# A change to a kernel

A Trainium2 kernel in Tile. Each change is traced through the code before it is run; then its result is given, and at the end why.

## The inputs

From the reference program:

~~~python
D_MODEL = 1024
BATCH = 1
SEQ = 256
DEPTH = 2
GRID_W = 64
CTX_LEN = 256
ATTN_HEADS = 4
ATTN_HEAD_DIM = 64
ATTN_V_DIM = 2 * ATTN_HEAD_DIM
ATTN_WIDTH = ATTN_HEADS * ATTN_V_DIM
QK_WIDTH = ATTN_HEADS * 2 * ATTN_HEAD_DIM
POOL_WINDOWS = (2, 4, 8, 16)
POOL_WIDTH = D_MODEL // 4
POOL_GROUP = POOL_WIDTH // len(POOL_WINDOWS)
CONV_WIDTH = D_MODEL // 4
CONV_KERNEL = 31
CONV_PAD = CONV_KERNEL // 2
MIX_WIDTH = ATTN_WIDTH + POOL_WIDTH + CONV_WIDTH
IN_WIDTH = 2 * QK_WIDTH + ATTN_WIDTH + POOL_WIDTH + 2 * CONV_WIDTH
SPLITS = (QK_WIDTH, 2 * QK_WIDTH, 2 * QK_WIDTH + ATTN_WIDTH,
          2 * QK_WIDTH + ATTN_WIDTH + POOL_WIDTH,
          2 * QK_WIDTH + ATTN_WIDTH + POOL_WIDTH + CONV_WIDTH)
FFN_HIDDEN = ((8 * D_MODEL + 3 * 256 - 1) // (3 * 256)) * 256
ROPE_THETA = 10000.0
EPS = 1e-6
BLOCK_Q = 128
HEAD_DIM = 64
MLA_HEADS = D_MODEL // 2 // HEAD_DIM
MLA_NOPE = 64
MLA_ROPE = 32
MLA_QK = MLA_NOPE + MLA_ROPE
MLA_V = HEAD_DIM
Q_BLOCK = 128
def setup_inputs(seed=0):
    out = dict(first_inputs(seed))
    for name, value in second_inputs(seed + 1).items():
        if name != "x":
            out[name + "_2"] = value
    return out
def setup_inputs(seed=0):
    import zlib
    import numpy as np
    out = dict(_drawn_inputs(seed))
    spreads = {}
    factors = {'norm1_g': 6.968,
     'q_norm_g': 8.0,
     'k_norm_g': 8.0,
     'lambda_q1': 4.4,
     'lambda_k1': 7.047,
     'subln_g': 7.154,
     'pool_scale': 8.0,
     'conv_dw_b': 8.0,
     'conv_ln_g': 8.0,
     'conv_ln_b': 8.0,
     'norm2_g': 5.604,
     'attn_norm_2': 6.51,
     'g_cq_2': 8.0,
     'g_ckv_2': 8.0,
     'g_mla_q_2': 8.0,
     'g_mla_k_2': 8.0,
     'g_dil_q_2': 8.0,
     'g_dil_k_2': 8.0,
     'ffn_norm_2': 2.938,
     'conv_b_2': 6.028,
     'lambda_q2': 8.0}
    for name, (base, spread) in spreads.items():
        noise = np.random.default_rng([zlib.crc32(name.encode()), seed]).standard_normal(out[name].shape)
        drawn = base * np.exp(spread * noise) if base else spread * noise
        out[name] = __import__('jax').numpy.asarray(drawn.astype(out[name].dtype))
    for name, factor in factors.items():
        out[name] = (out[name] * factor).astype(out[name].dtype)
    return out
~~~

## The kernel

This version passes the check below. Parts that the changes do not touch are left out, as marked.

~~~python
import math
from contextlib import ExitStack, nullcontext
import numpy as np
import concourse.bass as bass
import concourse.tile as tile
from concourse import mybir
F32 = mybir.dt.float32
F32R = mybir.dt.float32r
BF16 = mybir.dt.bfloat16
I32 = mybir.dt.int32
AF = mybir.ActivationFunctionType
ALU = mybir.AluOpType
AX = mybir.AxisListType
PSUM = mybir.MemoryType.PSUM if hasattr(mybir, "MemoryType") else bass.MemoryType.PSUM
DRAM = bass.MemoryType.DRAM
P = 128
D = 1024
KD = D // P
SEQ = 256
DEPTH = 2
GRID_W = 64
H1, HD = 4, 64
FF = 2816
NF = FF // P
EPS = 1e-6
CONV_K = 31
CPAD = CONV_K // 2
MH, MQK, MNOPE, MROPE = 8, 96, 64, 32
QL, KVL = 384, 256
DH = 8
THETA = 10000.0
MAGIC = float(0x5F3759DF)
RND = float(1.5 * 2 ** 23)
NEG = -1.0e30
LAG = 2
TAPS = 1.4
C_ID, C_COS, C_SIN, C_INVF, C_SELC, C_SELB, NCONST = 0, 128, 256, 384, 400, 402, 402 + 256
def _bucket(rel):
    nb, n = 16, np.abs(rel)
    max_exact = nb // 2
    large = max_exact + (
        np.log(np.maximum(n, 1).astype(np.float32) / np.float32(max_exact)) / np.float32(math.log(1024 / max_exact))
        * np.float32(nb - max_exact)
    ).astype(np.int32)
    large = np.minimum(large, nb - 1)
    return (rel > 0).astype(np.int32) * nb + np.where(n < max_exact, n, large)
# ... lines 47 to 81 left out
class _Kernel:
    def __init__(self, ctx, tc, io, out):
# ... lines 84 to 87 left out
        pool = lambda name, bufs, **kw: ctx.enter_context(tc.tile_pool(name=name, bufs=bufs, **kw))
# ... lines 89 to 104 left out
    def nm(self, s):
        self.n += 1
        return f"{s}{self.n}"
    def A8(self, shape, dt=F32):
        return self.big.tile(shape, dt, tag="A8", name=self.nm("a8_"))
    def S4(self, shape, dt=F32):
        return self.s4.tile(shape, dt, tag="S4", name=self.nm("s4_"))
    def S2(self, shape, dt=F32):
        return self.s2.tile(shape, dt, tag="S2", name=self.nm("s2_"))
    def sm(self, n, dt=F32):
        assert n <= 32
        t = self.small.tile([P, 32], dt, tag="sm", name=self.nm("sm_"))
        return t[:, :n]
    def bank(self, pool="aux"):
        return getattr(self, pool).tile([P, 512], F32, tag=pool, name=self.nm(f"{pool}_"))
    def dma(self, dst, src):
        last = self.last
        with self.tc.issue_after(last) if last is not None else nullcontext():
            i = self.nc.sync.dma_start(dst, src)
        self.last = getattr(i, "ins", i)
    def mm(self, o, lhsT, rhs, start=True, stop=True):
        self.nc.tensor.matmul(o, lhsT, rhs, start=start, stop=stop)
    def rstd(self, ss, n, inv_d):
        g = self.nc.gpsimd
        v, y = self.sm(n), self.sm(n)
        g.tensor_scalar(v, ss, float(inv_d), EPS, op0=ALU.mult, op1=ALU.add)
        g.tensor_tensor(y, v, self.mhalf[:, :n], op=ALU.pow)
        return y
    def rstd8(self, ss, n, inv_d, extra=1.0):
        v_ = self.nc.vector
        v, y, a = self.sm(n), self.sm(n), self.sm(n)
        v_.tensor_scalar(v, ss, float(inv_d), EPS, op0=ALU.mult, op1=ALU.add)
        v_.tensor_scalar(y.bitcast(I32), v.bitcast(I32), -0.5, MAGIC, op0=ALU.mult, op1=ALU.add)
        for it in range(3):
            v_.scalar_tensor_tensor(a, y, -0.5, y, op0=ALU.mult, op1=ALU.mult)
            v_.tensor_mul(a, a, v)
            v_.scalar_tensor_tensor(y, a, 1.5, y, op0=ALU.add, op1=ALU.mult)
        if extra != 1.0:
            v_.tensor_scalar(y, y, float(extra), None, op0=ALU.mult)
        return y
    def pop(self, n=1):
        for _ in range(min(n, len(self.later))):
            self.later.pop(0)()
    def flush(self):
        self.pop(len(self.later))
    def load(self, view, a, b):
        n = a * b
        raw = self.wraw.tile([P, 1024], F32, tag="raw", name=self.nm("raw_"))
        self.dma(raw[:, :n].rearrange("p (a b) -> p a b", a=a), view)
        return raw
    def piece(self, view, a, b):
        nc = self.nc
        n = a * b
        raw = self.load(view, a, b)
        hl = self.whl.tile([P, 2, 1024], F32R, tag="hl", name=self.nm("hl_"))
        nc.scalar.copy(hl[:, 0, :n], raw[:, :n])
        nc.vector.tensor_sub(hl[:, 1, :n], raw[:, :n], hl[:, 0, :n].bitcast(F32))
        hi = hl[:, 0, :n].rearrange("p (a b) -> p a b", a=a)
        lo = hl[:, 1, :n].rearrange("p (a b) -> p a b", a=a)
        return hi, lo
    def wview(self, w, k0, nk, c0, c1):
        return w[k0 * P:(k0 + nk) * P, c0:c1].rearrange("(k p) c -> p k c", p=P)
    def dense(self, stat, nk, w, c0, c1, toks, evac, splits=None, kpp=None, early=False):
        n = c1 - c0
        splits = splits or [(0, n)]
        kpp = kpp or max(1, 1024 // n)
        banks = {(t, j): self.bank("acc") for t in toks for j in range(len(splits))}
        for k0 in range(0, nk, kpp):
            kn = min(kpp, nk - k0)
            hi, lo = self.piece(self.wview(w, k0, kn, c0, c1), kn, n)
            for t in toks:
                for kk in range(kn):
                    k = k0 + kk
                    for j, (s0, s1) in enumerate(splits):
                        o = banks[t, j][:, :s1 - s0]
                        self.mm(o, stat(0, k, t), hi[:, kk, s0:s1], start=(k == 0), stop=False)
                        self.mm(o, stat(0, k, t), lo[:, kk, s0:s1], start=False, stop=False)
                        self.mm(o, stat(1, k, t), hi[:, kk, s0:s1], start=False, stop=(k == nk - 1))
                if early and k0 == 0:
                    self.flush()
                if k0 + kn == nk:
                    for j, (s0, s1) in enumerate(splits):
                        evac(t, j, banks[t, j][:, :s1 - s0])
            if k0 + kn < nk:
                self.pop(-(-len(self.later) * kpp // (nk - k0 - kn)))
            yield
    def transpose4(self, srcs, rows=P):
        b = self.bank()
        for j, s in enumerate(srcs):
            self.nc.tensor.transpose(b[:rows, j * P:(j + 1) * P], s, self.ident)
        return b[:rows, :len(srcs) * P].rearrange("p (j t) -> p j t", t=P)
    def setup(self):
        nc, io = self.nc, self.io
        km = self.cst.tile([P, NCONST], F32, tag="km", name="km")
# ... lines 199 to 208 left out
        self.mean_w = self.cst.tile([P, P], F32, tag="mean_w", name="mean_w")
        nc.gpsimd.memset(self.mean_w, 1.0 / 256.0)
        self.mean_c = self.mean_w[:, 0:1]
        self.ones = self.cst.tile([P, P], F32, tag="ones", name="ones")
        nc.gpsimd.memset(self.ones, 1.0)
        self.mhalf = self.cst.tile([P, 32], F32, tag="mhalf", name="mhalf")
# ... lines 215 to 222 left out
        self.cs = self.cst.tile([P, KD, 4], F32R, tag="cs", name="cs")
        self.csf = self.cst.tile([P, KD, 2], F32, tag="csf", name="csf")
# ... lines 225 to 228 left out
    def columns(self, items, tag):
        nc = self.nc
        n = max(r + ap.shape[0] for r, ap, _ in items)
        rows = self.setp.tile([n, P], F32, tag=f"rows{tag[:3]}", name=self.nm("rows"))
# ... lines 233 to 236 left out
        def turn():
            b = self.bank()
            nc.tensor.transpose(b[:, :n], rows, self.ident[:n, :n])
            cols = self.lay.tile([P, n], F32, tag=tag, name=self.nm(tag))
            nc.vector.tensor_copy(cols, b[:, :n])
            return cols
        return turn
    def ada_bias(self, l, part, dst):
        self.dma(dst, self.io["b_mod"][l:l + 1, part * D:(part + 1) * D].partition_broadcast(P))
# ... lines 246 to 275 left out
    def ada_sums(self, l, part, streams):
        accs = {s: self.S4([P, D]) for s in streams}
        for k in range(KD):
            raw = self.load(self.wview(self.io["w_mod"][l], k, 1, part * D, (part + 1) * D), 1, D)
            for s in streams:
                c = self.csf[:, k, s:s + 1]
                if k == 0:
                    self.nc.vector.tensor_scalar(accs[s], raw, c, None, op0=ALU.mult)
                else:
                    self.nc.vector.scalar_tensor_tensor(accs[s], raw, c, accs[s], op0=ALU.mult, op1=ALU.add)
            yield
        self._accs = accs
    def rows_to_cols(self, dst, bcol):
        rows, sel = self._rows
        for n in range(2):
            b = self.bank()
            for j in range(4):
                self.mm(b[:, 2 * j:2 * j + 2], rows[n][:, j * P:(j + 1) * P], sel)
            self.nc.vector.tensor_tensor(
                dst[:, 4 * n:4 * n + 4, :], b[:, 0:8].rearrange("p (k s) -> p k s", s=2),
                bcol[:, 4 * n:4 * n + 4].unsqueeze(2).to_broadcast([P, 4, 2]), op=ALU.add)
    def sums_to_cols(self, dst, bcol):
        for s, acc in self._accs.items():
            b = self.bank()
            for j in range(KD):
                self.mm(b[:, j:j + 1], acc[:, j * P:(j + 1) * P], self.ones[:, 0:1])
            self.nc.vector.tensor_add(dst[:, :, s], b[:, 0:KD], bcol)
    def rows_to_gates(self, gates):
        rows, _ = self._rows
        for n in range(2):
            for s, g in enumerate(gates):
                b = self.bank()
                self.mm(b, self.selb[s], rows[n])
                self.nc.vector.tensor_add(g[:, n * 512:(n + 1) * 512], g[:, n * 512:(n + 1) * 512], b)
    def sums_to_gates(self, gates):
        for s, acc in self._accs.items():
            for n in range(2):
                b = self.bank()
                self.mm(b, self.ones, acc[:, n * 512:(n + 1) * 512])
                self.nc.vector.tensor_add(
                    gates[s][:, n * 512:(n + 1) * 512], gates[s][:, n * 512:(n + 1) * 512], b)
    def gate(self, l, part, slot):
        g = self.gatep.tile([P, D], F32, tag=f"gate{slot}", name=self.nm("gate"), bufs=1)
        self.ada_bias(l, part, g)
        return g
    def mean_square(self, x, keep=False):
        ss, v, y = self.sm(2), self.sm(1), self.sm(1)
        if keep:
            y = self.lay.tile([P, 1], F32, tag=self.nm("rs"), name=self.nm("rs"))
        g = self.nc.gpsimd
        for h in range(2):
            junk = self.junkp.tile([P, 512], BF16, tag="junk", name=self.nm("jk"))
            self.nc.scalar.activation(
                junk, x[:, h * 512:(h + 1) * 512], AF.Square, scale=D ** -0.5, accum_out=ss[:, h:h + 1])
        g.tensor_scalar(v, ss[:, 0:1], ss[:, 1:2], EPS, op0=ALU.add, op1=ALU.add)
        g.tensor_tensor(y, v, self.mhalf[:, :1], op=ALU.pow)
        return y
    def parts(self, T):
        if T > 256:
            return [self.A8([P, 4, T], F32R) for _ in range(2)]
        t = self.A8([P, 2, 4, T], F32R)
        return [t[:, 0], t[:, 1]]
    def norm_out(self, T):
        if T <= 256:
            ts = [self.A8([P, 2, 4, T], F32R) for _ in range(2)]
            return [[t[:, 0], t[:, 1]] for t in ts]
        return [[self.A8([P, 4, T], F32R) for _ in range(2)] for _ in range(2)]
    def norm_front(self, x):
        xs, r = self.S4([P, D]), self.mean_square(x)
        for h in range(2):
            cs = slice(h * 512, (h + 1) * 512)
            self.nc.vector.tensor_scalar(xs[:, cs], x[:, cs], r, None, op0=ALU.mult)
        return xs
# ... lines 349 to 371 left out
    def norm_T(self, res, toks, G, S, out, scaled=True):
        for t in toks:
            self.norm_back(self.norm_front(res(t)) if scaled else res(t), t, G, S, out)
    def norm_step(self, res, G, S, out):
        def done(t):
            xs = self.norm_front(res(t))
            self.later.append(lambda: self.norm_back(xs, t, G, S, out))
        return done
    def ffn_pair(self, hT, T, w, fp, act, split=False):
# ... lines 381 to 388 left out
        def products(dst, h, hi, lo, c0, c1):
            for j in range(2):
                o = dst[j][:, c0:c1]
                for kk in range(4):
                    wh, wl = hi[:, kk, j * P:(j + 1) * P], lo[:, kk, j * P:(j + 1) * P]
                    self.mm(o, wh, hT[0][h][:, kk, c0:c1], start=(h == 0 and kk == 0), stop=False)
                    self.mm(o, wh, hT[1][h][:, kk, c0:c1], start=False, stop=False)
                    self.mm(o, wl, hT[0][h][:, kk, c0:c1], start=False, stop=(h == 1 and kk == 3))
        held = []
        for dst, off in ((g, 0), (u, FF)):
            for h in range(2):
                c0 = off + fp * 256
                hi, lo = self.piece(self.wview(w, 4 * h, 4, c0, c0 + 256), 4, 256)
                if split:
                    products(dst, h, hi, lo, 0, 256)
                    held.append((dst, h, hi, lo))
                    self.flush()
                else:
                    products(dst, h, hi, lo, 0, T)
# ... lines 408 to 413 left out
    def glu(self, T):
        nc = self.nc
        def act(f, g, u, hi, lo):
            th = self.S2([P, T])
            nc.scalar.activation(th, g, AF.Tanh, scale=0.5)
            nc.vector.scalar_tensor_tensor(th, th, 1.0, g, op0=ALU.add, op1=ALU.mult)
            nc.vector.scalar_tensor_tensor(th, th, 0.5, u, op0=ALU.mult, op1=ALU.mult)
            nc.scalar.copy(hi, th)
            nc.vector.tensor_sub(lo, th, hi.bitcast(F32))
        return act
# ... lines 424 to 441 left out
    def ffn_narrow(self, hT, w1, w2, act, evac, done=None):
        acc = [[self.bank("acc") for _ in range(2)] for _ in range(2)]
        def second(fps, hids):
# ... lines 445 to 448 left out
            for t in range(2):
                for n in range(2):
# ... lines 451 to 457 left out
                    if fps[-1] == NF // 2 - 1:
                        evac(t, n, acc[t][n])
                        self.flush()
                if done is not None and fps[-1] == NF // 2 - 1:
                    done(t)
        hids, last = {}, NF // 2 - 1
        for fp in range(NF // 2):
            yield from self.ffn_pair(hT, 256, w1, fp, act)
            hids[fp] = self._hid
            if 0 < fp < last:
# ... lines 468 to 472 left out
    def ffn_wide(self, hT, w1, w2, act, evac, done):
        def second(acc, fps, hids, n, first, last):
            ps = [self.piece(self.wview(w2, 2 * fp, 2, n * 512, (n + 1) * 512), 2, 512) for fp in fps]
            for t in range(4):
# ... lines 477 to 484 left out
                if last:
                    evac(t, n, acc[t])
                    self.flush()
                    if n == 1 and fps[-1] == NF // 2 - 1:
                        done(t)
        for fps in (range(0, 6), range(6, 11)):
            hids, prev = {}, None
            acc = [self.bank("acc") for _ in range(4)]
            for fp in fps:
                yield from self.ffn_pair(hT, 512, w1, fp, act, split=(fp == 0))
                hids[fp] = self._hid
                if prev is not None:
# ... lines 497 to 508 left out
    def setup1(self, l):
# ... lines 510 to 528 left out
        lay = lambda shape, tag: self.lay.tile(
            shape, F32, tag=tag if len(shape) == 4 and shape[1] == 2 or tag == "poolw" else f"{tag}{l}", name=f"{tag}{l}")
        gb = self.setp.tile([P, 6, HD], F32, tag="gb", name=self.nm("gb"))
# ... lines 532 to 538 left out
        S = _Space()
# ... lines 540 to 565 left out
    def modulation(self, S, l, which, gname):
        lay = lambda tag: self.lay.tile([P, 2, KD], F32, tag=f"{tag}{l}{which}", name=f"{tag}{l}{which}")
        G, Sv = lay("G"), lay("S")
        for s in range(2):
            self.nc.vector.scalar_tensor_tensor(
                G[:, s, :], S.mod[:, 2 * which + 1, :, s], 1.0, S.cols[:, S.at[gname]:S.at[gname] + KD],
                op0=ALU.add, op1=ALU.mult)
            self.nc.vector.tensor_copy(Sv[:, s, :], S.mod[:, 2 * which, :, s])
        return (lambda t: G[:, t // 2, :]), (lambda t: Sv[:, t // 2, :])
    def start(self):
# ... lines 576 to 584 left out
        G = self.lay.tile([P, 2, KD], F32, tag="G00", name="G00")
        Sv = self.lay.tile([P, 2, KD], F32, tag="S00", name="S00")
# ... lines 587 to 614 left out
        def turn():
            for t in range(4):
                x = res[t // 2][:, t % 2, :]
                nc.vector.tensor_scalar(x, x, self.mean_square(x), None, op0=ALU.mult)
                for h in range(2):
                    b = self.transpose4([x[:, (4 * h + j) * P:(4 * h + j + 1) * P] for j in range(4)])
                    dst = xT[h][:, :, t * P:(t + 1) * P]
                    if h == 0:
                        nc.vector.tensor_copy(dst, b)
                    else:
                        nc.scalar.copy(dst, b)
# ... lines 626 to 645 left out
        S = self.setup1(0)
# ... lines 647 to 656 left out
    def qk_chunk(self, S, which, stat, w_in, toks, dstT, rq, gname):
# ... lines 658 to 661 left out
        def evac(t, j, b):
            nc.scalar.copy(s[:, t, :], b)
            sq = self.S2([P, 512])
            nc.scalar.activation(sq, b, AF.Square)
            nc.vector.tensor_reduce(ssq[:, t * 8:(t + 1) * 8], sq.rearrange("p (g d) -> p g d", d=HD), AX.X, ALU.add)
        def rope(t):
            sv = s[:, t, :].rearrange("p (g d) -> p g d", d=HD)
            tmp = self.S2([P, 8, HD])
            s4 = sv.rearrange("p g (i e) -> p g i e", e=2)
            t4 = tmp.rearrange("p g (i e) -> p g i e", e=2)
            B4 = S.ropeB[:, which, t, :].rearrange("p (i e) -> p i e", e=2)
            for e in range(2):
                nc.vector.tensor_mul(
                    t4[:, :, :, e], s4[:, :, :, 1 - e], B4[:, :, e].unsqueeze(1).to_broadcast([P, 8, 32]))
            nc.vector.tensor_mul(sv, sv, S.ropeA[:, which, t, :].unsqueeze(1).to_broadcast([P, 8, HD]))
            nc.vector.tensor_add(sv, sv, tmp)
        def finish(t):
            if t < 2:
                rope(t)
            if which == 1:
                sv = s[:, t, :].rearrange("p (g d) -> p g d", d=HD)
                nc.vector.tensor_mul(
                    sv, sv, self.rk[:, t * 8:(t + 1) * 8].unsqueeze(2).to_broadcast([P, 8, HD]))
        def turn(t):
            b2 = self.transpose4([s[:, t, j * P:(j + 1) * P] for j in range(4)])
            d = dstT[:, :, t * P:(t + 1) * P]
            if t < 2:
                nc.scalar.copy(d, b2)
            else:
                nc.scalar.activation(d, b2, AF.Identity, scale=S.col(gname))
        c0 = which * 512
        yield from self.dense(stat, KD, w_in, c0, c0 + 512, toks, evac)
        r = self.rstd8(ssq[:, :8 * nt], 8 * nt, 1.0 / HD, HD ** -0.5 if which == 0 else 1.0)
        if which == 0:
# ... lines 696 to 701 left out
    def out_proj(self, mstat, w, T, evac, done, first=4):
        k1, k2 = first, 4 - first
        nt = T // P
        toks = range(nt)
        def mms(o, t, k, hi, lo, start, stop):
            self.mm(o, mstat(0, k, t), hi, start=start, stop=False)
            self.mm(o, mstat(0, k, t), lo, start=False, stop=False)
            self.mm(o, mstat(1, k, t), hi, start=False, stop=stop)
        if nt == 2:
            acc = [[self.bank("acc") for _ in range(2)] for _ in toks]
            cs = [slice(0, 512), slice(512, 1024)]
            for k in range(k1, k1 + 4):
                hi, lo = self.piece(self.wview(w, k, 1, 0, D), 1, D)
                for t in toks:
                    for n in range(2):
                        mms(acc[t][n], t, k, hi[:, 0, cs[n]], lo[:, 0, cs[n]], k == k1, False)
                yield
            ps = [self.piece(self.wview(w, k, 1, 0, D), 1, D) for k in range(k2, k2 + 4)]
            for t in toks:
                for n in range(2):
                    for k in range(4):
                        mms(acc[t][n], t, k2 + k, ps[k][0][:, 0, cs[n]], ps[k][1][:, 0, cs[n]], False, k == 3)
                    evac(t, n, acc[t][n])
                self.flush()
                done(t)
            return
        for n in range(2):
            acc = [self.bank("acc") for _ in toks]
            load = lambda k: self.piece(self.wview(w, k, 2, n * 512, (n + 1) * 512), 2, 512)
            if n == 0:
                for k0 in (k1, k1 + 2):
                    hi, lo = load(k0)
                    for t in toks:
                        for j in range(2):
                            mms(acc[t], t, k0 + j, hi[:, j, :], lo[:, j, :], k0 + j == k1, False)
                    yield
            ks = (k2, k2 + 2) if n == 0 else (k1, k1 + 2, k2, k2 + 2)
            ps = [load(k0) for k0 in ks]
            for t in toks:
                for i, k0 in enumerate(ks):
                    for j in range(2):
                        mms(acc[t], t, k0 + j, ps[i][0][:, j, :], ps[i][1][:, j, :],
                            n == 1 and i == 0 and j == 0, i == len(ks) - 1 and j == 1)
                evac(t, n, acc[t])
                self.flush()
                if n == 1:
                    done(t)
    def layer1(self, l, S, xin, hT):
# ... lines 750 to 753 left out
        TQ = len(q_toks) * P
# ... lines 755 to 758 left out
        if l > 0:
            conv = self.conv_proj(hT, w_in, TQ, len(streams))
            next(conv)
            self.flush()
            for _ in conv:
                pass
# ... lines 765 to 769 left out
        rq = self.lay.tile([P, 4, 8], F32, tag=f"rq{l}", name=f"rq{l}")
        def main():
            yield from self.qk_chunk(S, 0, stat, w_in, q_toks, qT, rq, "q_norm_g")
            yield from self.qk_chunk(S, 1, stat, w_in, kv_toks, kT, rq, "k_norm_g")
            yield from self.pool_mix(S, stat, w_in, q_toks, band, mB)
            v.append(self.A8([P, 4, 512]))
            yield from self.dense(
                stat, KD, w_in, 1024, 1536, kv_toks, lambda t, j, b: nc.scalar.copy(v[0][:, t, :], b))
        v = []
        self.weave(main(), self.conv_mix(S, TQ, len(streams), mB), TAPS)
        self.flush()
        v = v[0]
        mA = self.parts(TQ)
        mstat = lambda hl, k, t: (mA if k < 4 else mB)[hl][:, k % 4, t * P:(t + 1) * P]
        res = {}
        def add(gts):
            def evac(t, n, b):
                cs = slice(n * 512, (n + 1) * 512)
                tmp = self.S2([P, 512])
                nc.vector.tensor_mul(tmp, b, gts[t // 2][:, cs])
                r = res[t // 2][:, t % 2, cs]
                nc.vector.tensor_add(r, r, tmp)
            return evac
        hT2 = None
        if not last:
            gates = [self.gate(l, 2, s) for s in streams]
            def side():
                yield from self.ada_rows_parts(l, 2)
                self.rows_to_gates(gates)
                for p, d in ((3, 2), (4, 3)):
                    yield from self.ada_rows_parts(l, p)
                    self.rows_to_cols(S.mod[:, d], S.part(p))
            rf = lambda t: res[t // 2][:, t % 2, :]
            out = self.out_proj(mstat, io["w_out"][l], TQ, add(gates), lambda t: done(t))
            def side_all():
                yield from side()
                for _ in range(2):
                    next(out)
                    yield
            self.weave(self.diff_attention(S, qT, kT, v, rq, q_toks, mA, LAG), side_all(), 26 / 17)
            for s, name in enumerate(("x", "ctx")):
                res[s] = self.reload(name)
# ... lines 812 to 817 left out
            def side2():
# ... lines 819 to 822 left out
                nxt.append(self.setup1(l + 1))
                yield from self.ada_sums(l, 5, streams)
                self.sums_to_gates(g2)
                nx = nxt[0]
                nx.rest()
                yield from self.setup2()
                self.gate_next = self.gate(l + 1, 2, 2)
                for p, d, st in ((0, 0, [0, 1]), (1, 1, [0, 1]), (3, 2, [0]), (4, 3, [0])):
                    yield from self.ada_sums(l + 1, p, st)
                    self.sums_to_cols(nx.mod[:, d], nx.part(p))
                yield from self.ada_sums(l + 1, 2, [0])
                self.sums_to_gates([self.gate_next])
            end = {}
            def done_ffn(t):
                if t == 0:
                    end["hT"] = self.norm_out(512)
                    end["step"] = self.norm_step(rf, *self.modulation(nxt[0], l + 1, 0, "n1"), end["hT"])
                end["step"](t)
            self.weave(
                self.ffn_wide(hT2, io["w_ffn_in"][l], io["w_ffn_out"][l], self.glu(512), add(g2), done_ffn),
                side2(), 0.85)
# ... lines 844 to 847 left out
        out = self.out_proj(mstat, io["w_out"][l], TQ, add([self.gate_next]), lambda t: done(t))
        self.weave(
            self.diff_attention(S, qT, kT, v, rq, q_toks, mA, LAG), (next(out) for _ in range(4)), 0.5)
        hT2 = self.norm_out(256)
        done = self.norm_step(lambda t: xin[:, t, :], G2, S2, hT2)
        for _ in out:
            pass
        self.flush()
        g2 = [self.gate(l, 5, 0)]
        def side3():
            yield from self.ada_sums(l, 5, [0])
            self.sums_to_gates(g2)
            bias.extend(self.dil_bias())
            nxt.append(self.prepare2(0))
            yield
            yield
            nxt[0].rest()
        bias, nxt, end = [], [], {}
        done = self.norm2(xin, lambda: nxt[0], end)
        self.weave(
            self.ffn_narrow(hT2, io["w_ffn_in"][l], io["w_ffn_out"][l], self.glu(256), add(g2), done), side3(), 0.5)
        return nxt[0], bias, end
    def reload(self, name):
        r = self.A8([P, 2, D])
        for tt in range(2):
            self.dma(r[:, tt, :], self.io[name][0, tt * P:(tt + 1) * P, :])
        return r
    def weave(self, main, side, rate):
        due = 0.0
        for _ in main:
            due += rate
            while due >= 1.0:
                due -= 1.0
                next(side, None)
        for _ in side:
            pass
    def pool_mix(self, S, stat, w_in, q_toks, band, mB):
# ... lines 885 to 888 left out
            def average(gp):
                pb = self.bank()
                for g in range(2):
                    for kt in range(2):
                        self.mm(pb[:, g * 256:(g + 1) * 256], u[:, kt, gp * P:(gp + 1) * P],
                                band[:, kt, 2 * gp + g, :], start=(kt == 0), stop=(kt == 1))
                nc.scalar.copy(pT[0:64, gp, :], pb[0:64, 0:256])
                nc.scalar.copy(pT[64:128, gp, :], pb[64:128, 256:512])
            def mix(gp):
                yb = self.bank()
                self.mm(yb[:, 0:256], S.pw[:, gp, :], pT[:, gp, :])
                hi, lo = (mB[q][:, gp, s * 256:(s + 1) * 256] for q in range(2))
                nc.scalar.activation(hi, yb[:, 0:256], AF.Identity, scale=S.col("ps", gp))
                nc.vector.scalar_tensor_tensor(
                    lo, yb[:, 0:256], S.col("ps", gp), hi.bitcast(F32), op0=ALU.mult, op1=ALU.subtract)
# ... lines 904 to 908 left out
        for k0 in range(0, KD, 4):
# ... lines 910 to 921 left out
            if k0 == 0:
                self.flush()
            yield
    def conv_room(self, ns):
        nc = self.nc
        self.up = up = self.conv.tile([P, 2, ns, SEQ + 2 * CPAD], F32, tag="up", name=self.nm("up"))
        nc.gpsimd.memset(up[:, :, :, 0:CPAD], 0.0)
        nc.gpsimd.memset(up[:, :, :, CPAD + SEQ:], 0.0)
    def conv_gate(self, ct, a, b, T, ns):
        th = self.S2([P, T])
        self.nc.scalar.activation(th, b[:, :T], AF.Tanh, scale=0.5)
        self.nc.vector.scalar_tensor_tensor(
            self.up[:, ct, :, CPAD:CPAD + SEQ], th.rearrange("p (s t) -> p s t", s=ns), 1.0,
            a[:, :T].rearrange("p (s t) -> p s t", s=ns), op0=ALU.add, op1=ALU.mult)
# ... lines 936 to 997 left out
    def diff_attention(self, S, qT, kT, v, rq, toks, mA, lag):
# ... lines 999 to 1022 left out
        def back(h, t, p):
            kt = keys(t)
            if h == 0:
                obank[t] = self.bank("ob")
            tb = self.transpose4([p[:, 0, j * P:(j + 1) * P] for j in range(len(kt))])
            aT = self.S2([P, len(kt), P])
            nc.scalar.copy(aT, tb)
            for j in range(len(kt)):
                self.mm(obank[t][:, h * P:(h + 1) * P], aT[:, j, :], v[:, kt[j], h * P:(h + 1) * P],
                        start=(j == 0), stop=(j == len(kt) - 1))
            if h == H1 - 1:
                norm(t)
# ... lines 1035 to 1044 left out
            def turn():
                tb = self.transpose4([on[:, i, :] for i in range(H1)])
                hi, lo = (mA[q][:, :, t * P:(t + 1) * P] for q in range(2))
                nc.scalar.activation(hi, tb, AF.Identity, scale=S.sg)
                nc.vector.scalar_tensor_tensor(lo, tb, S.sg, hi.bitcast(F32), op0=ALU.mult, op1=ALU.subtract)
            self.later.append(turn)
        run = []
        for t in toks:
            for h in range(H1):
                run.append((h, t, front(h, t)))
                if h == 3:
                    self.flush()
                if len(run) > lag:
                    back(*run.pop(0))
# ... lines 1059 to 1062 left out
    def setup2(self):
        nc, io = self.nc, self.io
        pr = self.small.tile([2, P], I32, tag="posr", name="posr", bufs=1)
        self.dma(pr, io["positions_2"].rearrange("o (t p) -> (o t) p", p=P))
        rb = self.small.tile([33, 8], F32, tag="relb", name="relb", bufs=1)
# ... lines 1068 to 1073 left out
        prf = self.small.tile([2, P], F32, tag="posf", name="posf", bufs=1)
# ... lines 1075 to 1097 left out
        self.mcos = self.lay.tile([P, 2, 16], F32, tag="mcos", name="mcos")
        self.msin = self.lay.tile([P, 2, 16], F32, tag="msin", name="msin")
# ... lines 1100 to 1107 left out
        yield
        yield
        dr = self.dram.tile([8, P, 511], F32, tag="dbias", name="dbias")
        nc.scalar.dma_start(dr, bv.unsqueeze(1).to_broadcast([8, P, 511]))
        self.dr = dr
    def dil_bias(self):
        out = []
        a = self.dr[:, :, :]
        for qt in range(2):
            t = self.A8([P, DH, SEQ])
            src = bass.AP(tensor=a.tensor, offset=a.offset + 255 - qt * P, ap=[[510, P], [P * 511, DH], [1, SEQ]])
            self.dma(t, src)
            out.append(t)
        return out
    def prepare2(self, l):
        nc, io = self.nc, self.io
        rows = lambda ap: ap.rearrange("(k p) -> k p", p=P)
        at, it, r = {}, [], 0
        for name, ap in (
            ("an", rows(io["attn_norm_2"][l])), ("fn", rows(io["ffn_norm_2"][l])), ("cq", rows(io["g_cq_2"][l])),
            ("ckv", rows(io["g_ckv_2"][l])), ("cb", rows(io["conv_b_2"][l])), ("w0", rows(io["conv_w_2"][l, 0])),
            ("mq", io["g_mla_q_2"][l:l + 1, 0:MNOPE]), ("mk", io["g_mla_k_2"][l:l + 1, 0:MNOPE]),
        ):
            at[name] = r
            it.append((r, ap, 0))
            r += ap.shape[0]
        for name in ("g_dil_q_2", "g_dil_k_2"):
            at[name] = r
            it += [(r, io[name][l:l + 1, :], 0), (r, io[name][l:l + 1, :], HD)]
            r += 1
        ta = self.columns(it, f"c2a_{l}")
        tb = self.columns([(0, rows(io["conv_w_2"][l, 1]), 0), (44, rows(io["conv_w_2"][l, 2]), 0)], f"c2b_{l}")
        gb = self.setp.tile([P, 2, MROPE], F32, tag="gb2", name=self.nm("gb"))
        for j, name in enumerate(("g_mla_q_2", "g_mla_k_2")):
            self.dma(gb[:, j, :], io[name][l:l + 1, MNOPE:MQK].partition_broadcast(P))
        S = _Space()
        def rest():
            ca, cb = ta(), tb()
            lay = lambda shape, tag: self.lay.tile(shape, F32, tag=f"{tag}{l}", name=f"{tag}{l}")
            S.cols = lambda name, n: ca[:, at[name]:at[name] + n]
            S.col = lambda name, j=0: ca[:, at[name] + j:at[name] + j + 1]
            S.wc = lambda t, f: (
                ca[:, at["w0"] + f:at["w0"] + f + 1] if t == 0 else cb[:, (t - 1) * 44 + f:(t - 1) * 44 + f + 1])
            S.kgain = lay([P, 1], "kgain")
            nc.vector.memset(S.kgain, 1.0)
            nc.vector.tensor_mul(S.kgain[0:MNOPE], S.col("mq")[0:MNOPE], S.col("mk")[0:MNOPE])
            S.dgain = lay([P, 1], "dgain")
            nc.vector.tensor_mul(S.dgain, S.col("g_dil_q_2"), S.col("g_dil_k_2"))
            S.rA, S.rB = lay([P, 2, 2, MROPE], "mropeA"), lay([P, 2, 2, MROPE], "mropeB")
            for j in range(2):
                for tt in range(2):
                    for e in range(2):
                        sl, so = slice(e * 16, (e + 1) * 16), slice((1 - e) * 16, (2 - e) * 16)
                        nc.vector.tensor_mul(S.rA[:, j, tt, sl], self.mcos[:, tt, :], gb[:, j, sl])
                        nc.vector.scalar_tensor_tensor(
                            S.rB[:, j, tt, sl], self.msin[:, tt, :], -1.0 if e == 0 else 1.0, gb[:, j, so],
                            op0=ALU.mult, op1=ALU.mult)
        S.rest = rest
        return S
    def norm2(self, xres, space, end):
        def done(t):
            if t == 0:
                end["hT"], end["rs"] = self.norm_out(SEQ), {}
            gain = space().cols("an", KD)
            x = xres[:, t, :]
            end["rs"][t] = self.mean_square(x, keep=True)
            self.later.append(lambda: self.norm_back(x, t, lambda t: gain, None, end["hT"]))
        return done
    def layer2(self, l, S, xres, bias, begin):
        nc, io = self.nc, self.io
        toks = [0, 1]
        last = l == DEPTH - 1
        hT, rs = begin["hT"], begin["rs"]
        rA, rB, col, wc, kgain, dgain = S.rA, S.rB, S.col, S.wc, S.kgain, S.dgain
        lay = lambda shape, tag: self.lay.tile(shape, F32, tag=f"{tag}{l}", name=f"{tag}{l}")
        def rope(x, which, t, heads):
            tmp = self.S2([P, heads, MROPE])
            for e in range(2):
                sl, so = slice(e * 16, (e + 1) * 16), slice((1 - e) * 16, (2 - e) * 16)
                nc.vector.tensor_mul(
                    tmp[:, :, sl], x[:, :, so], rB[:, which, t, sl].unsqueeze(1).to_broadcast([P, heads, 16]))
            nc.vector.tensor_mul(x, x, rA[:, which, t, :].unsqueeze(1).to_broadcast([P, heads, MROPE]))
            nc.vector.tensor_add(x, x, tmp)
        res = lambda t: xres[:, t, :]
        stat = lambda hl, k, t: hT[hl][k // 4][:, k % 4, t * P:(t + 1) * P]
        w_in = io["w_in_2"][l]
        mm, rstd = self.mm, self.rstd8
        lat = self.A8([P, 2, QL + KVL + MROPE])
        lat = {t: lat[:, t, :] for t in toks}
        ms, skr = {t: self.sm(2) for t in toks}, {t: self.sm(1) for t in toks}
        def square(b, t, n, out):
            jk = self.junkp.tile([P, 512], BF16, tag="junk", name=self.nm("jk"))
            nc.scalar.activation(jk[:, :n], b, AF.Square, scale=rs[t], accum_out=out)
        latT = [self.A8([P, 5, SEQ], F32R) for _ in range(2)]
        def turn_latent(t, q, j0, j1, g):
            for j in range(j0, j1):
                v = lat[t][:, j * P:(j + 1) * P]
                nc.vector.tensor_scalar(v, v, rl[t][q], None, op0=ALU.mult)
            b = self.transpose4([lat[t][:, j * P:(j + 1) * P] for j in range(j0, j1)])
            for j in range(j0, j1):
                hi, lo = (latT[x][:, j, t * P:(t + 1) * P] for x in range(2))
                gc = col(g, j - j0)
                nc.scalar.activation(hi, b[:, j - j0, :], AF.Identity, scale=gc)
                nc.vector.scalar_tensor_tensor(
                    lo, b[:, j - j0, :], gc, hi.bitcast(F32), op0=ALU.mult, op1=ALU.subtract)
        rl = {t: {} for t in toks}
        def ev_cq(t, j, b):
            nc.scalar.activation(lat[t][:, 0:QL], b, AF.Identity, scale=rs[t])
            square(b, t, QL, ms[t][:, 0:1])
            rl[t][0] = self.rstd(ms[t][:, 0:1], 1, 1.0 / QL)
            self.later.append(lambda: turn_latent(t, 0, 0, 3, "cq"))
        def ev_ckv(t, j, b):
            nc.scalar.activation(lat[t][:, QL:], b, AF.Identity, scale=rs[t])
            square(b[:, 0:KVL], t, KVL, ms[t][:, 1:2])
            square(b[:, KVL:], t, MROPE, skr[t])
            rl[t][1] = self.rstd(ms[t][:, 1:2], 1, 1.0 / KVL)
            self.later.append(lambda: turn_latent(t, 1, 3, 5, "ckv"))
            rope(lat[t][:, QL + KVL:].unsqueeze(1), 1, t, 1)
        dT = self.A8([P, 2, 4, SEQ])
        dqT, dkT = dT[:, 0], dT[:, 1]
        drq = lay([P, 2, 8], "drq")
        def dil_chunk(which, c0, dstT):
            sv = self.S4([P, 2, 512])
            def evac(t, j, b):
                s, sq, ssq = sv[:, t, :], self.S2([P, 512]), self.sm(8)
                nc.scalar.activation(s, b, AF.Identity, scale=rs[t])
                nc.scalar.activation(sq, b, AF.Square, scale=rs[t])
                nc.vector.tensor_reduce(ssq, sq.rearrange("p (g d) -> p g d", d=HD), AX.X, ALU.add)
                r8 = rstd(ssq, 8, 1.0 / HD, HD ** -0.5 if which == 0 else 1.0)
                if which == 0:
                    nc.vector.tensor_copy(drq[:, t, :], r8)
                else:
                    s3 = s.rearrange("p (g d) -> p g d", d=HD)
                    nc.vector.tensor_mul(s3, s3, r8.unsqueeze(2).to_broadcast([P, 8, HD]))
                def turn():
                    b2 = self.transpose4([s[:, j * P:(j + 1) * P] for j in range(4)])
                    d = dstT[:, :, t * P:(t + 1) * P]
                    if which == 0:
                        nc.scalar.copy(d, b2)
                    else:
                        nc.scalar.activation(d, b2, AF.Identity, scale=dgain)
                self.later.append(turn)
            yield from self.dense(stat, KD, w_in, c0, c0 + 512, toks, evac)
        base = QL + KVL + MROPE
        lstat = lambda hl, k, t: latT[hl][:, k, t * P:(t + 1) * P]
        qT, kT = self.A8([P, MH, SEQ]), self.A8([P, MH, SEQ])
        vv = self.A8([P, 2, 2, 512])
        mrq = lay([P, 2, 8], "mrq")
        qs, ssq, ks, ssk = {}, {}, {}, {}
        def ev_q(t, j, b):
            if j == 0:
                qs[t], ssq[t] = self.S4([P, MH, MQK]), self.sm(8)
            q3 = b.rearrange("p (h d) -> p h d", d=MQK)
            hs = slice(4 * j, 4 * j + 4)
            nc.scalar.copy(qs[t][:, hs, :], q3)
            sq = self.S2([P, 4, MQK])
            nc.scalar.activation(sq, q3, AF.Square)
            nc.vector.tensor_reduce(ssq[t][:, hs], sq, AX.X, ALU.add)
            if j == 0:
                return
            rope(qs[t][:, :, MNOPE:], 0, t, MH)
            nc.vector.tensor_copy(mrq[:, t, :], rstd(ssq[t], 8, 1.0 / MQK, MQK ** -0.5))
            def turn(g):
                b2 = self.transpose4([qs[t][:, 4 * g + i, :] for i in range(4)], rows=MQK)
                nc.scalar.copy(qT[0:MQK, 4 * g:4 * g + 4, t * P:(t + 1) * P], b2)
            for g in range(2):
                self.later.append(lambda g=g: turn(g))
        def ev_kv(t, j, b):
            if j == 0:
                if t == 0:
                    kk = self.A8([P, 2, MH, MQK])
                    ks[0], ks[1] = kk[:, 0], kk[:, 1]
                ssk[t] = self.sm(8)
            b3 = b.rearrange("p (h d) -> p h d", d=P)
            hs = slice(4 * j, 4 * j + 4)
            nc.scalar.copy(ks[t][:, hs, 0:MNOPE], b3[:, :, 0:MNOPE])
            nc.scalar.copy(vv[:, 0, t, 256 * j:256 * (j + 1)].rearrange("p (h d) -> p h d", d=64), b3[:, :, MNOPE:])
            sq = self.S2([P, 4, MNOPE])
            nc.scalar.activation(sq, b3[:, :, 0:MNOPE], AF.Square)
            nc.vector.tensor_reduce(ssk[t][:, hs], sq, AX.X, ALU.add)
            if j == 0:
                return
            nc.vector.tensor_scalar(ssk[t], ssk[t], skr[t], None, op0=ALU.add)
            r8 = rstd(ssk[t], 8, 1.0 / MQK)
            nc.vector.tensor_mul(
                ks[t][:, :, 0:MNOPE], ks[t][:, :, 0:MNOPE], r8.unsqueeze(2).to_broadcast([P, MH, MNOPE]))
            nc.vector.tensor_mul(
                ks[t][:, :, MNOPE:], lat[t][:, QL + KVL:].unsqueeze(1).to_broadcast([P, MH, MROPE]),
                r8.unsqueeze(2).to_broadcast([P, MH, MROPE]))
            def turn(g):
                b2 = self.transpose4([ks[t][:, 4 * g + i, :] for i in range(4)], rows=MQK)
                nc.scalar.activation(
                    kT[0:MQK, 4 * g:4 * g + 4, t * P:(t + 1) * P], b2, AF.Identity, scale=kgain[0:MQK])
            for g in range(2):
                self.later.append(lambda g=g: turn(g))
        def drain(g):
            for _ in g:
                pass
        drain(self.dense(stat, KD, w_in, 0, QL, toks, ev_cq, kpp=2, early=True))
        drain(self.dense(stat, KD, w_in, QL, base, toks, ev_ckv, kpp=2))
        drain(dil_chunk(0, base, dqT))
        drain(self.dense(lstat, 3, io["w_uq_2"][l], 0, 768, toks, ev_q, splits=[(0, 384), (384, 768)]))
        drain(self.dense(lambda hl, k, t: lstat(hl, 3 + k, t), 2, io["w_ukv_2"][l], 0, D, toks, ev_kv,
                         splits=[(0, 512), (512, 1024)]))
        drain(dil_chunk(1, base + 512, dkT))
        mix = [self.A8([P, 8, SEQ], F32R) for _ in range(2)]
        turned = []
        def attention(q_of, k_of, rqt, bias_of, vi):
            st = {}
            def front(t, hp):
                if hp == 0:
                    st[t] = [None, self.sm(8)]
                d = st[t][1]
                sb = self.bank().rearrange("p (h k) -> p h k", h=2)
                for i in range(2):
                    mm(sb[:, i, :], q_of(hp + 2 * i, t), k_of(hp + 2 * i))
                p, mx, nm = self.S2([P, 2, SEQ]), self.sm(2), self.sm(2)
                rr = rqt[:, t, hp:hp + 3:2]
                if bias_of is None:
                    nc.vector.tensor_reduce(mx, sb, AX.X, ALU.max)
                    nc.vector.scalar_tensor_tensor(nm, mx, -1.0, rr, op0=ALU.mult, op1=ALU.mult)
                else:
                    for i in range(2):
                        nc.vector.scalar_tensor_tensor(
                            p[:, i, :], sb[:, i, :], rr[:, i:i + 1], bias_of(hp + 2 * i, t),
                            op0=ALU.mult, op1=ALU.add)
                    nc.vector.tensor_reduce(mx, p, AX.X, ALU.max)
                    nc.vector.tensor_scalar(nm, mx, -1.0, None, op0=ALU.mult)
                for i in range(2):
                    h = hp + 2 * i
                    if bias_of is None:
                        nc.scalar.activation(p[:, i, :], sb[:, i, :], AF.Exp, scale=rr[:, i:i + 1],
                                             bias=nm[:, i:i + 1], accum_out=d[:, h:h + 1])
                    else:
                        nc.scalar.activation(
                            p[:, i, :], p[:, i, :], AF.Exp, bias=nm[:, i:i + 1], accum_out=d[:, h:h + 1])
                return t, hp, p
            def back(t, hp, p):
                if hp == 0:
                    st[t][0] = self.bank("ob")
                ob, d = st[t]
                tb = self.transpose4([p[:, i, j * P:(j + 1) * P] for i in range(2) for j in range(2)])
                pT = self.S2([P, 4, P])
                nc.scalar.copy(pT, tb)
                for i in range(2):
                    h = hp + 2 * i
                    for j in range(2):
                        mm(ob[:, h * 64:(h + 1) * 64], pT[:, 2 * i + j, :], vv[:, vi, j, h * 64:(h + 1) * 64],
                           start=(j == 0), stop=(j == 1))
                if hp < 5:
                    return
                rc = self.sm(8)
                nc.vector.reciprocal(rc, d)
                on = self.S2([P, 512])
                nc.vector.tensor_mul(
                    on.rearrange("p (h d) -> p h d", d=64), ob.rearrange("p (h d) -> p h d", d=64),
                    rc.unsqueeze(2).to_broadcast([P, 8, 64]))
                def turn():
                    tb = self.transpose4([on[:, j * P:(j + 1) * P] for j in range(4)])
                    hi, lo = (mix[q][:, 4 * vi:4 * vi + 4, t * P:(t + 1) * P] for q in range(2))
                    nc.scalar.copy(hi, tb)
                    nc.vector.tensor_sub(lo, tb, hi.bitcast(F32))
                    turned.append(t)
                self.later.append(turn)
            run = []
            for t in toks:
                for hp in (0, 1, 4, 5):
                    run.append(front(t, hp))
                    self.pop()
                    if len(run) > LAG:
                        back(*run.pop(0))
                    yield
            for x in run:
                back(*x)
                yield
        sl = lambda h: slice((h % 2) * 64, (h % 2) * 64 + 64)
        def main():
            yield from attention(
                lambda h, t: qT[0:MQK, h, t * P:(t + 1) * P], lambda h: kT[0:MQK, h, :], mrq, None, 0)
            yield from attention(
                lambda h, t: dqT[sl(h), h // 2, t * P:(t + 1) * P], lambda h: dkT[sl(h), h // 2, :], drq,
                lambda h, t: bias[t][:, h, :], 1)
        def ev_add(t, n, b):
            cs = slice(n * 512, (n + 1) * 512)
            nc.vector.tensor_add(res(t)[:, cs], res(t)[:, cs], b)
        out = self.out_proj(lambda hl, k, t: mix[hl][:, k, t * P:(t + 1) * P],
                            io["w_out_2"][l], SEQ, ev_add, lambda t: done(t), first=0)
        def side():
            yield from self.dense(
                stat, KD, w_in, base + 1024, base + 1536, toks,
                lambda t, j, b: nc.scalar.activation(vv[:, 1, t, :], b, AF.Identity, scale=rs[t]))
            while len(turned) < 2:
                yield
            for _ in range(4):
                next(out)
                yield
                yield
        self.weave(main(), side(), 0.8)
        hT2 = self.norm_out(SEQ)
        done = self.norm_step(res, lambda t: S.cols("fn", KD), None, hT2)
        drain(out)
        self.flush()
        nxt, end = [], {}
        def side2():
            if not last:
                yield
                yield
                nxt.append(self.prepare2(l + 1))
                yield
                yield
                nxt[0].rest()
        self.weave(
            self.ffn_narrow(hT2, io["w_up_2"][l], io["w_down_2"][l], self.conv_glu(wc, lambda f: col("cb", f)), ev_add,
                            self.store if last else self.norm2(xres, lambda: nxt[0], end)), side2(), 0.5)
        return None if last else nxt[0], end
    def run(self):
        self.setup()
        S, hT = self.start()
        S, x, hT = self.layer1(0, S, None, hT)
        self.store = lambda t: self.nc.sync.dma_start(self.out[0, t * P:(t + 1) * P, :], x[:, t, :])
        S, bias, begin = self.layer1(1, S, x, hT)
        for l in range(DEPTH):
            S, begin = self.layer2(l, S, x, bias, begin)
_INS = [
    "x", "c", "ctx", "c_ctx", "w_mod", "b_mod", "norm1_g", "w_in", "q_norm_g", "k_norm_g", "lambda_q1", "lambda_k1",
    "lambda_q2", "lambda_k2", "subln_g", "pool_w", "pool_scale", "conv_dw_w", "conv_dw_b", "conv_ln_g", "conv_ln_b",
    "w_out", "norm2_g", "w_ffn_in", "w_ffn_out", "positions_2", "rel_bias_2", "attn_norm_2", "w_in_2", "g_cq_2",
    "g_ckv_2", "w_uq_2", "w_ukv_2", "g_mla_q_2", "g_mla_k_2", "g_dil_q_2", "g_dil_k_2", "w_out_2", "ffn_norm_2",
    "w_up_2", "conv_w_2", "conv_b_2", "w_down_2",
]
def kernel(**inputs):
    import concourse.bacc as bacc
    from concourse.bass_utils import run_bass_kernel_spmd
    nc = bacc.Bacc("TRN2", target_bir_lowering=False, num_devices=1)
    arrays, io = {}, {}
    for name in _INS:
        arrays[f"in_{name}_dram"] = np.ascontiguousarray(inputs[name])
    for name, a in _constants().items():
        arrays[f"in_{name}_dram"] = a
    for full, a in arrays.items():
        io[full[3:-5]] = nc.dram_tensor(full, a.shape, mybir.dt.from_np(a.dtype), kind="ExternalInput").ap()
    out = nc.dram_tensor("out_0_dram", (1, SEQ, D), F32, kind="ExternalOutput").ap()
    with tile.TileContext(nc) as tc:
        with ExitStack() as ctx:
            _Kernel(ctx, tc, io, out).run()
    r = run_bass_kernel_spmd(nc, [arrays], core_ids=[0])
    return r.results[0]["out_0_dram"]
~~~

## The check

Each version is built for the chip and then run in the instruction-level simulator with its race detector on. The run must end, and the outputs must be finite and agree with the reference within bounds. A version can fail by a data race, a semaphore race, a deadlock, NaN or inf, wrong values, a read of memory that it has not written, or a refusal by the build. The simulator fills memory that was never written with NaN and refuses most reads of bytes that still belong to an earlier tile. Tile gives a tile its slot at its first write; tiles of one tag take their slots in the order in which the code first writes them, while other ready work may be reordered; a deadlock over slots is found when the kernel is built.

## Change 1, to the kernel above

~~~diff
--- before.py
+++ after.py
@@ -1305,11 +1305,10 @@
                 pass
         drain(self.dense(stat, KD, w_in, 0, QL, toks, ev_cq, kpp=2, early=True))
         drain(self.dense(stat, KD, w_in, QL, base, toks, ev_ckv, kpp=2))
-        drain(dil_chunk(0, base, dqT))
         drain(self.dense(lstat, 3, io["w_uq_2"][l], 0, 768, toks, ev_q, splits=[(0, 384), (384, 768)]))
         drain(self.dense(lambda hl, k, t: lstat(hl, 3 + k, t), 2, io["w_ukv_2"][l], 0, D, toks, ev_kv,
                          splits=[(0, 512), (512, 1024)]))
-        drain(dil_chunk(1, base + 512, dkT))
+        drain(dil_chunk(0, base, dqT))
         mix = [self.A8([P, 8, SEQ], F32R) for _ in range(2)]
         turned = []
         def attention(q_of, k_of, rqt, bias_of, vi):
@@ -1393,6 +1392,8 @@
         out = self.out_proj(lambda hl, k, t: mix[hl][:, k, t * P:(t + 1) * P],
                             io["w_out_2"][l], SEQ, ev_add, lambda t: done(t), first=0)
         def side():
+            yield from dil_chunk(1, base + 512, dkT)
+            self.flush()
             yield from self.dense(
                 stat, KD, w_in, base + 1024, base + 1536, toks,
                 lambda t, j, b: nc.scalar.activation(vv[:, 1, t, :], b, AF.Identity, scale=rs[t]))
@@ -1402,7 +1403,7 @@
                 next(out)
                 yield
                 yield
-        self.weave(main(), side(), 0.8)
+        self.weave(main(), side(), 0.6)
         hT2 = self.norm_out(SEQ)
         done = self.norm_step(res, lambda t: S.cols("fn", KD), None, hT2)
         drain(out)
~~~

### Trace

1. Hunks, in order.
- Hunk 1a: `drain(dil_chunk(0, base, dqT))` leaves its place before the `w_uq_2` dense; touches `dqT`, `drq`, an S4 tile `sv`, acc banks, `self.later`.
- Hunk 1b: it replaces `drain(dil_chunk(1, base + 512, dkT))`, directly before `mix`.
- Hunk 2: `dil_chunk(1, ...)` and `self.flush()` open `side()`; touches `dkT = dT[:, 1]`, `self.later`, aux banks.
- Hunk 3: weave rate 0.8 becomes 0.6, which sets how many side steps are traced per main step.

2. Hunk 1a: is `latT` complete before the `w_uq_2` dense reads it? `turn_latent` writes `latT`, and it runs only from `self.later`. In `dense`, evac runs when `k0 + kn == nk`, and the pop runs only `if k0 + kn < nk`.
- First dense (cq): nk=8, kpp=2, k0=0,2,4,6. `early` flushes at k0=0. At k0=6 `ev_cq` appends two turns, (t=0, j 0..2) and (t=1, j 0..2). No pop follows.
- Second dense (ckv): after k0=0, pop(ceil(2·2/6)=1); after k0=2, pop(ceil(1·2/4)=1). Both cq turns are traced, so `latT[x][:, 0:3, :]` is written for both tokens. At k0=6 `ev_ckv` appends two ckv turns, for j=3,4.
- The uq dense reads `lstat(hl, k, t)` for k=0,1,2, all written in the second dense. Closed by those two pops.

3. Is `latT[:, 3:5]` written before the `w_ukv_2` dense reads it? The removed chunk used to pop the ckv turns; the uq dense has to do it now. n=768, kpp=max(1, 1024//768)=1, nk=3.
- After k0=0: pop(ceil(2·1/2)=1), turn for t=0.
- After k0=1: pop(ceil(1·1/1)=1), turn for t=1.
- k0=2: `ev_q` appends four `qT` turns.
Both ckv turns precede the ukv dense, which reads index 3+k for k=0,1. The writes come first.

4. Hunk 1b: `qT`, `kT`, `dqT`. The ukv dense has n=1024, kpp=1, nk=2; after k0=0 it pops ceil(4/1)=4, all `qT` turns. At k0=1 `ev_kv` appends four `kT` turns. `dil_chunk(0)` has n=512, kpp=2: pops ceil(8/6)=2, ceil(4/4)=1, ceil(2/2)=1, so `kT` is fully written. Its last step writes `drq` and leaves two `dqT` turns, which `self.pop()` traces on main steps 1 and 2. `dqT` is first read on main step 11.

5. Main's step count. Each `attention` yields 8 times for fronts (2 toks × hp 0,1,4,5) and twice for the leftover `back` calls, since LAG=2. The first attention takes steps 1 to 10. The second attention's `front(0, 0)` is traced on step 11, before that step's yield.

6. Hunks 2 and 3: side steps against main steps. `due` after each yield, with s marking a `next(side)`: 0.6; 1.2 s1; 0.8; 1.4 s2; about 1.0 s3 (step 5, or step 6 if rounding falls short); s4 on step 7; s5 on step 9; s6 on step 10 at the earliest, step 11 under rounding.
- s1 to s4: `dil_chunk(1)`, k0=0,2,4,6; evac on s4 queues two `dkT` turns.
- Main step 8 pops one, and step 9 or the flush on s5 the other. `dkT` is written in full before step 11 reads `dkT[sl(h), h // 2, :]`. Closed by `self.flush()`.

7. Is `vv[:, 1]` written before it is read? Its one writer is the evac `nc.scalar.activation(vv[:, 1, t, :], b, ...)` of the v dense, on that dense's fourth step. That dense takes s5 (k0=0), s6, s7, s8 (k0=6). s8 needs 0.6·n ≥ 8: n=13 gives 7.8, n=14 gives 8.4. The write is traced after main step 14 yields, with a margin rounding cannot bridge.
The reader is `back`: `mm(ob[...], pT[...], vv[:, vi, j, h * 64:(h + 1) * 64], ...)` with vi=1. `len(run) > LAG` first holds on the third front, main step 13: back(0, hp=0) reads `vv[:, 1, j, 0:64]` and `[128:192]` for j=0,1. Step 14: back(0, hp=1) reads `[64:128]` and `[192:256]`. Both are traced before the write. In the passing version s4 fell on step 5 or 6.
The tile `vv` has its slot from `ev_kv`, which writes only `vv[:, 0, ...]`. Half 1 of that A8 slot holds no byte written under the name `vv`; dependencies follow trace order, so the later write is ordered after these reads.

8. What sits in those bytes? A8 is the shared large-tile tag, and many tiles took it through both `layer1` calls. The pool's `bufs` is left out. With that many earlier tiles, the slot most plausibly holds an earlier tile's bytes, which the simulator refuses.

9. Slots. `sv` of chunk 1 and two acc banks now live during attention, beside the `ob` and aux tags. Pool sizes in `__init__` are left out, so a slot deadlock cannot be counted. The tail `while len(turned) < 2` ends: the first attention's turns are queued on steps 6 and 10 and popped within main. The moved instructions keep their engines and operands.

10. Forecast. The read of unwritten `vv[:, 1]` on main step 13 of layer l=0 is certain on every schedule and ranks first; a slot deadlock is only possible. The run should stop at that matmul on a read of memory that `vv` never wrote.

Verdict before the run: it reads memory that it has not written, or goes out of bounds (chance of passing: 3 in 100).

### Result

The version read memory that it had not written, or went out of bounds.

~~~text
RuntimeError: Attempt to read data for sbuf tensor a8_1371_8663 (id: 1090) accessed memory that's potentially conflicting with
  - a8_844_5178 (line 109, 
~~~

## Trying a fix

Step 7 found this read; step 8 foresaw the earlier owner. `a8_1371_8663` (id 1090) is the A8 tile being read, likely `vv`; `a8_844_5178`, with its cut "line 109,", is the older tile. The 0.6 rate places the eighth side step after main step 13.

~~~diff
--- before.py
+++ after.py
@@ -1404,5 +1404,5 @@
                 yield
                 yield
-        self.weave(main(), side(), 0.6)
+        self.weave(main(), side(), 0.8)
         hT2 = self.norm_out(SEQ)
         done = self.norm_step(res, lambda t: S.cols("fn", KD), None, hT2)
~~~

At 0.8 the eighth side step follows main step 10, or 11 under rounding, so `vv[:, 1]` is written before step 13. `dkT` turns are flushed by side step 5, before step 11. Both moved chunks stay moved. A slot deadlock in S2, `sm` or A8 remains possible because pool sizes are left out; the added tiles are released by work already traced, so this weighs little. Chance of passing: 88 in 100.

The patched version passed the check.

The passing run confirms the new order of the write to `vv[:, 1]` and its reads, and shows no slot deadlock; no chip ran it. The patch cures the fault in the simulated program and keeps both moved chunks, giving up only the lower rate. By the same count 0.7 would also serve, untested: 12 main steps give 8.4, so the eighth side step precedes step 13. The message does not print `vv`; but of the A8 tiles that `side()` writes, `dkT` in `dT` is complete before main step 11 at either rate, so by the count only `vv` is read too early at 0.6.

## Why change 1 failed

The rule comes from the code: `weave` fixes the trace order, and Tile derives dependencies from that order, so a read traced before its write is never made to wait for it. Before the change the v `dense` opened `side()`, and its fourth step, reached on main step 5 or 6, wrote `vv[:, 1]` well ahead of the second `attention`.

A chip would be harmed too (not run): four heads of token tile 0 would multiply stale bytes in place of values.

The trace in hindsight. Step 7 decided it.

Step 6 is false in "step 9 or the flush on s5 the other": step 9 is a leftover `back(*x)` with no `self.pop()`, so only the `self.flush()` on s5 traces the second `dkT` turn. The conclusion on `dkT` stands.

Step 8 guessed an earlier tile's bytes without the left-out `bufs`; the message bears it out. Step 9 could not count slots for the same reason; the failing version built and ran, so no slot deadlock arose, and the patched version has none either. The layer named in step 10 is likely, not printed in the message.

To carry over. When the steps of either generator given to `weave` or its rate change, recount where each part of a tile that one generator writes and the other reads is written, and compare it with the place of its first read.
